# A change to a kernel

A Trainium2 kernel in Tile. Each change is traced through the code before it is run; then its result is given, and at the end why.

## The inputs

From the reference program:

~~~python
D_MODEL = 2048
BATCH = 1
SEQ = 256
DEPTH = 2
DEC_BATCH = 8
DEC_SEQ = 4
PAST_LEN = 2048
PAGE_SIZE = 128
S5_WIDTH = D_MODEL // 2
CONV_WIDTH = D_MODEL - S5_WIDTH
S5_GROUP_CH = 16
S5_GROUPS = S5_WIDTH // S5_GROUP_CH
S5_STATE = 64
IN_COLS = S5_WIDTH + 2 * CONV_WIDTH
CONV_K = 31
D_FF = (11 * D_MODEL) // 4
FFN_K = 3
PE_DIM = 256
LN_EPS = 1e-5
DT_MIN = 1e-3
DT_MAX = 1e-1
ALPHA = (2.0 * DEPTH) ** 0.25
BETA = (8.0 * DEPTH) ** -0.25
kernel_name = "hymba_s5_conformer_convffn_deepnorm_step"
~~~

The reference program's inputs, by name, type and shape:

~~~text
x_prompt: float32 [1, 256, 2048]
x_sample: float32 [8, 4, 2048]
state_s5_re: float32 [2, 8, 64, 64]
state_s5_im: float32 [2, 8, 64, 64]
cache_conv: float32 [2, 8, 30, 1024]
cache_ffn_conv: float32 [2, 8, 2, 11264]
p_prompt: float32 [2, 1, 256, 256]
p_sample: float32 [2, 8, 4, 256]
w_in: float32 [2, 2048, 3072]
s5_lam_re: float32 [2, 64, 64]
s5_lam_im: float32 [2, 64, 64]
s5_log_dt: float32 [2, 64]
s5_b_re: float32 [2, 64, 64, 16]
s5_b_im: float32 [2, 64, 64, 16]
s5_c_re: float32 [2, 64, 16, 64]
s5_c_im: float32 [2, 64, 16, 64]
s5_d: float32 [2, 64, 16]
s5_w_glu: float32 [2, 1024, 1024]
conv_w: float32 [2, 31, 1024]
conv_b: float32 [2, 1024]
conv_ln_g: float32 [2, 1024]
conv_ln_b: float32 [2, 1024]
w_out: float32 [2, 2048, 2048]
ln1_g: float32 [2, 2048]
ln1_b: float32 [2, 2048]
ffn_w_up: float32 [2, 2048, 11264]
ffn_conv_w: float32 [2, 3, 11264]
ffn_conv_b: float32 [2, 11264]
ffn_w_down: float32 [2, 5632, 2048]
ln2_g: float32 [2, 2048]
ln2_b: float32 [2, 2048]
pe_w: float32 [2, 256, 2048]
pe_w_gate: float32 [2, 2048, 2048]
ln3_g: float32 [2, 2048]
ln3_b: float32 [2, 2048]
~~~

## The kernel

This version passes the check below. Parts that the changes do not touch are left out, as marked.

~~~python
from contextlib import ExitStack
import concourse.bass as bass
import concourse.tile as tile
from concourse import mybir
from concourse.masks import make_identity
F32 = mybir.dt.float32
F32R = mybir.dt.float32r
I32 = mybir.dt.int32
AF = mybir.ActivationFunctionType
OP = mybir.AluOpType
P = 128
DM = 2048
KD = DM // P
SEQ = 256
NB = 8
NT = 4
TOK = SEQ + NB * NT
DEPTH = 2
GROUPS = 64
ST = 64
CIN = 16
NPAIR = GROUPS // 2
S5C = 8
CVC = 8
CK = 31
FF = 44
FH = (15, 15, 14)
PEK = 2
EPS = 1e-5
ALPHA = (2.0 * DEPTH) ** 0.25
CW = 30 + SEQ + 1
CS = CK - 1 + NT + 1
CBW = CW + NB * CS
STW = CBW - 3
EW = 2 + SEQ + NB * 6
TG = TOK // 3
STEP = 4
NCH = TOK // STEP
UB = 8
SB = 8
SPLIT_AHEAD = 2
# ... lines 42 to 56 stand in the diff
B_LAG = 6000.0
M0_LAG = 8000.0
L0_LAG = 4000.0
LOOK = 1
EARLY_LAG = 7000.0
EARLY_RATE = 0.5
EV_GAP = 10
NATIVE = 10
G_CUT = (32, 40, 64, 64)
U_AT = {1: [4], 2: [5], 3: [6], 4: [7]}
PRM = {}
_o = 0
for _n, _w in (("ln1_g", 16), ("ln1_b", 16), ("ln2_g", 16), ("ln2_b", 16),
               ("conv_b", 8), ("conv_ln_g", 8), ("conv_ln_b", 8), ("s5_d", 8),
               ("ffn_conv_w0", 88), ("ffn_conv_w1", 88), ("ffn_conv_w2", 88), ("ffn_conv_b", 88)):
    PRM[_n] = _o
    _o += _w
NPRM = _o
NMIX = PRM["ffn_conv_w0"]
EPARTS = ((0, 1), (2, 3, 4, 5), (6, 7), (8, 9), (10, 11, 12, 13), (14, 15))
def _order(mat, ms, ks, g):
    ms, ks = list(ms), list(ks)
    out = [(mat, k, m) for k in ks for m in ms[:g]]
    for m in ms[g:]:
        out += [(mat, k, m) for k in ks]
    return out
def layer_phases():
    ph = [("u0", _order("w_in", range(4), range(KD), 4))]
    for j in range(CVC):
        ph.append((f"p{j}", _order("w_in", [8 + j, 16 + j], range(KD), 0)))
        if j in U_AT:
            ph.append((f"v{j}", _order("w_in", U_AT[j], range(KD), 0)))
    ph.append(("g", _order("s5_w_glu", range(8), range(8), 4)))
    ph.append(("o", _order("w_out", range(KD), range(KD), 5)))
    for z, ms in enumerate(EPARTS[:3]):
        ph.append((f"e{z}", _order("pe_w", ms, range(PEK), 0)))
    j0 = 0
    for h, n in enumerate(FH):
        ms = [m for j in range(j0, j0 + n) for m in (j, FF + j)]
        ph.append((f"up{h}", _order("ffn_w_up", ms, range(KD), 5 if h == 0 else 0)))
        ks = list(range(j0, j0 + n))
        dn = [("ffn_w_down", k, m) for m in (0, 1) for k in ks[:-2]]
        dn += [("ffn_w_down", k, m) for m in (0, 1) for k in ks[-2:]]
        dn += _order("ffn_w_down", range(2, KD), ks, 0)
        ph.append((f"dn{h}", dn))
        j0 += n
    for z, ms in enumerate(EPARTS[3:]):
        ph.append((f"e{3 + z}", _order("pe_w", ms, range(PEK), 0)))
    ph.append(("pg", _order("pe_w_gate", range(KD), range(KD), 5)))
    return ph
PHASES = layer_phases()
NBLK = sum(len(b) for _, b in PHASES)
NUNIT = NBLK // UB
assert NUNIT * UB == NBLK
class Meter:
    def __init__(self, core, eng):
        self.core, self.eng = core, eng
    def __getattr__(self, name):
        f = getattr(self.eng, name)
        def call(out, *args, **kw):
# ... lines 117 to 123 stand in the diff
    def __init__(self, *t):
        self.t = t
    def __getitem__(self, ix):
        return self.t[ix[1]]
class Core:
# ... lines 129 to 137 stand in the diff
        self.lz, self.lz_n = None, 0
        self.pos = 0
        self.next_dma = 0
        self.next_hi = 0
        self.next_lo = 0
        self.raw = {}
        self.sub = {}
        self.nblk = DEPTH * NBLK
        self.early = {}
    def stream_dma(self, upto):
        upto = min(upto, self.nblk // UB - 1)
        while self.next_dma <= upto:
            u = self.next_dma
            t = self.wp.tile([P, UB * P], F32, tag="wraw", name="wraw", bufs=RAW_BUFS)
            self.nc.sync.dma_start(t, self.a["wts"][u])
            self.raw[u] = t
            self.next_dma += 1
    def stream_hi(self, upto):
        upto = min(upto, self.nblk // SB - 1)
        while self.next_hi <= upto:
            s = self.next_hi
            if s < NATIVE:
                self.stream_dma(s)
                self.sub[s] = [self.raw.pop(s)]
                self.next_hi += 1
                self.stream_dma(s + RAW_BUFS - 1)
                continue
            self.stream_dma(s + 1)
            hi = self.wp.tile([P, SB * P], F32R, tag="whi", name="whi", bufs=SUB_BUFS)
            self.nc.scalar.activation(hi, self.raw[s], AF.Copy)
            self.sub[s] = [hi]
            self.next_hi += 1
    def stream_lo(self, upto):
        upto = min(upto, self.nblk // SB - 1)
        while self.next_lo <= upto:
            s = self.next_lo
            self.stream_hi(s)
# ... lines 175 to 178 left out
            self.V.tensor_tensor(lo, self.raw.pop(s), self.sub[s][0].bitcast(F32), OP.subtract)
            self.sub[s].append(lo)
            self.next_lo += 1
            self.stream_dma(s + RAW_BUFS)
    def next_block(self):
        s, o = divmod(self.pos, SB)
        if o == 0:
            ahead = min(SPLIT_AHEAD, s)
            self.stream_hi(s + ahead + 1)
            self.stream_lo(s + ahead)
            self.sub.pop(s - 1, None)
        if o % TICK == 0:
            if s < NATIVE:
                self.need(2 * s + o // 4)
            self.tick()
        self.pos += 1
        return [w[:, o * P:(o + 1) * P] for w in self.sub[s]]
    def start(self, gen, rate):
        b = [gen, rate, 0.0]
        self.bg.append(b)
        return b
    def defer(self, n, fn):
        self.late.append([n, fn])
    def at(self, ns, fn):
        self.timed.append((self.pe_t + ns, fn))
    def run_timed(self, force=False):
        for x in list(self.timed):
            if force or x[0] <= self.pe_t:
                self.timed.remove(x)
                x[1]()
    def flush(self):
        while self.late:
            self.late.pop(0)[1]()
    def tick(self):
        for x in self.late:
            x[0] -= 1
        while self.late and self.late[0][0] <= 0:
# ... lines 216 to 225 stand in the diff
            b[2] = min(b[2] + b[1], 2 * b[1])
# ... lines 227 to 233 stand in the diff
            if b in self.bg:
                self.bg.remove(b)
            if b is self.scan:
                self.scan = None
# ... lines 238 to 244 stand in the diff
            self.step(b)
            self.run_timed(True)
    def among(self, gens):
        while gens:
            for g in list(gens):
                try:
                    x = next(g)
                except StopIteration:
                    gens.remove(g)
                    break
                if x is not None:
                    yield x
                    break
            else:
                yield None
    def pipeline(self, n, stages):
        last = max(d for d, _ in stages)
        for t in range(n + last):
            for d, f in stages:
                if 0 <= t - d < n:
                    f(t - d)
            if t >= last:
                yield
    def lazy(self, gen):
        self.lz, self.lz_n = gen, 0
    def need(self, k):
        while self.lz is not None and self.lz_n <= k + LOOK:
            try:
                next(self.lz)
                self.lz_n += 1
            except StopIteration:
                self.lz = None
    def acc_tile(self):
        while self.evq and self.evq[0][0] <= self.acc_n - 5:
            self.evict()
        self.acc_n += 1
        return self.ps.tile([P, 512], F32, tag="acc", name="acc", bufs=5)
    def evict(self):
        self.evq.pop(0)[1]()
        self.ev_pos = self.pos
    def sums(self, blocks):
        tot = {}
        for _, k, m in blocks:
            tot[m] = tot.get(m, 0) + 1
        return tot, {m: 0 for m in tot}, {}
    def run(self, blocks, xs, evac, sums=None, wide=False):
        nc = self.nc
        tot, seen, accs = sums or self.sums(blocks)
        k0, pend = blocks[0][1], []
        for _, k, m in blocks:
            if pend and k != k0:
                for out, w, xl in pend:
                    nc.tensor.matmul(out, w, xl, start=False, stop=False)
                pend = []
            w = self.next_block()
            if m not in accs:
                if wide and len(accs) == 4:
                    accs[m] = (1 << 30, self.ps.tile([P, 512], F32, tag="one", name="acc5", bufs=1))
                else:
                    t = self.acc_tile()
                    accs[m] = (self.acc_n, t)
            out = accs[m][1][:, :TOK]
            n = seen[m]
            first, last = n == 0, n == tot[m] - 1
            if len(w) == 1:
                self.pe_t += 485.0
# ... lines 311 to 317 stand in the diff
                    pend.append((out, w[0], xl))
                else:
                    nc.tensor.matmul(out, w[0], xl, start=False, stop=False)
                    nc.tensor.matmul(out, w[1], xh, start=False, stop=last)
            seen[m] += 1
            if last:
                a, t = accs.pop(m)
                self.evq.append((a, lambda m=m, t=t: evac(m, t[:, :TOK])))
            if self.evq and self.pos - self.ev_pos >= EV_GAP:
                self.evict()
        while self.evq:
            self.evict()
    def strips(self, out, w, x, start, stop):
        for b in range(4):
            c = slice(32 * b, 32 * b + 32)
            self.nc.tensor.matmul(out[c], w[:, c], x, start=start, stop=stop, tile_position=(0, 32 * b))
    def ln_begin(self, n):
        return {"n": n, "i": 0}
    def ln_tile(self, tag, bufs=1):
        return self.lp.tile([P, TOK], F32, tag=tag, name=tag, bufs=bufs)
    def ln_banks(self, st, n):
        if st["n"] != DM:
            return [self.acc_tile() for _ in range(n)]
        t = self.ps.tile([P, 2, 512], F32, tag="two", name="lnp", bufs=1)
        return [t[:, i] for i in range(n)]
    def ln_acc(self, st, v, last=False):
        nc = self.nc
        i = st["i"]
        st["i"] += 1
        if i == 0:
            def mean():
                cps = self.ln_banks(st, 1)[0]
                nc.tensor.matmul(cps[:, :TOK], self.ones_1, v, start=True, stop=True)
                st["c"], st["s1"], st["s2"] = self.ln_tile("ln_c"), self.ln_tile("ln_s1"), self.ln_tile("ln_s2")
                nc.scalar.activation(st["c"], cps[:, :TOK], AF.Copy, scale=1.0 / P)
                st["v0"] = v
# ... lines 354 to 372 left out
    def ln_pre(self, st, v, scale=1.0):
        def pre():
            st["pre"] = True
            self.V.scalar_tensor_tensor(v, v, scale, st["c"], op0=OP.mult, op1=OP.subtract)
        self.defer(3, pre)
    def ln_finish(self, st, fill=None, keep=False, subs=()):
# ... lines 379 to 402 left out
        def sub(n=1):
            while subs and n:
# ... lines 405 to 435 left out
        V.scalar_tensor_tensor(dg, self.ident[:TG, :TG].rearrange("p (o t) -> p o t", o=1).to_broadcast([TG, 3, TG]),
                               -1.0, y.rearrange("p (z o) -> p z o", o=1).to_broadcast([TG, 3, TG]),
# ... lines 438 to 441 left out
        if keep:
            for k, n in (("md", "ln_s1"), ("r", "ln_s2")):
                t = self.ln_tile(n)
                nc.scalar.activation(t, st[k], AF.Copy, scale=mul if k == "md" else 1.0)
# ... lines 446 to 453 left out
    def split_hi(self, k, src, scale=1.0):
        self.nc.scalar.activation(self.xh[k], src, AF.Copy, scale=scale)
    def split_lo(self, k, src, scale=1.0):
        if scale == 1.0:
            self.V.tensor_tensor(self.xl[k], src, self.xh[k].bitcast(F32), OP.subtract)
        else:
            self.V.scalar_tensor_tensor(self.xl[k], src, scale, self.xh[k].bitcast(F32),
                                                op0=OP.mult, op1=OP.subtract)
    def split_x(self, k, src, scale=1.0):
        self.split_hi(k, src, scale)
        self.split_lo(k, src, scale)
# ... lines 465 to 474 left out
    def ln_layer(self, st, which, fill=None):
        nc = self.nc
        early = 2 if which == 3 else 2
        self.ln_finish(st, fill, subs=[lambda m=m: self.ln_sub(st, self.x32[m]) for m in range(early)])
        gb = [(self.prm(f"ln{which}_g", m), self.prm(f"ln{which}_b", m)) for m in range(KD)]
        def norm(m):
            t = self.ln_scale(st, self.x32[m])
            g, b = gb[m]
            nc.scalar.activation(self.xh[m], t, AF.Identity, bias=b, scale=g)
            nc.scalar.activation(self.x32[m], t, AF.Identity, bias=b, scale=g)
        def low(m):
            self.V.tensor_tensor(self.xl[m], self.x32[m], self.xh[m].bitcast(F32), OP.subtract)
        self.lazy(self.pipeline(KD, ((2, norm), (3, low), (0, lambda m: m < early or self.ln_sub(st, self.x32[m])))))
# ... lines 488 to 490 left out
    def setup(self, mp):
        nc, a = self.nc, self.a
        C = DEPTH * NPAIR
        V = self.V
        room = [(self.stack_tile(mp).rearrange("p s w -> p (s w)"), 4 * STW // C)]
        room += [(self.sm[n].rearrange("p q i m -> p (q i m)"), k) for n, k in (("e", 16), ("o", 13))]
        used = [0]
        def tl(w=C):
            k = -(-w // C)
            while used[0] + k > room[0][1]:
# ... lines 501 to 529 left out
        thr = mp.tile([P, C], F32R, tag="yw", name="thr", bufs=1)
# ... lines 531 to 544 left out
        V.tensor_copy(self.fint, t1)
        sn, sh, cm, cs = tl(), tl(), tl(), tl()
        yield None
        nc.scalar.activation(sn, f, AF.Sin, scale=6.283185307179586)
        nc.scalar.activation(sh, f, AF.Sin, scale=3.141592653589793)
# ... lines 550 to 585 left out
        def cmul(o, x, y, n):
            w = [u[:, :n] for u in u1]
            y = [v.rearrange("p (k c) -> p k c", k=1).to_broadcast([P, n, C]) for v in y]
# ... lines 589 to 611 left out
        self.pe_t += 1700.0
        yield from self.wait(1500.0)
# ... lines 614 to 617 left out
    def wait(self, ns):
        t = self.pe_t + ns
        for _ in range(40):
            if self.pe_t >= t:
                return
            yield None
    def until(self, t):
        yield from self.wait(t - self.pe_t)
    def stack_tile(self, mp):
        return mp.tile([P, 4, STW], F32, tag="stack", name="stack", bufs=1)
    def s5_load(self, l, c, pool, eng, which):
        a = self.a
        if which == "b":
            bt = pool.tile([P, 4, 2, ST], F32, name="sbt", tag="sbt", bufs=1)
            eng.dma_start(bt, a["s5b"][l, c])
            return bt
        if which == "q":
            qb = pool.tile([P, 4, 2, ST], F32, name="sqb", tag="sqb", bufs=1)
            for q in range(4):
                w = self.qd[l * NPAIR + 4 * c + q].rearrange("s g w -> (s g) w")
                src = bass.AP(tensor=w.tensor, offset=w.offset, ap=[[P, 8], [0, CIN], [1, P]])
                eng.dma_start(qb[:, q].rearrange("p i s -> p (i s)"), src)
            return qb
        cc = pool.tile([P, 4, 2, CIN], F32, name="scc", tag="scc", bufs=1)
        eng.dma_start(cc, a["s5c"][l][:, 4 * c:4 * c + 4])
        bc = pool.tile([P, 4, 2, CIN], F32, name="sbc", tag="sbc", bufs=1)
        eng.dma_start(bc, a["s5bs"][l][:, 4 * c:4 * c + 4])
        return cc, bc
    def s5_into(self, m, bt, qb):
        V = self.V
        shp = [P, 4, 2, ST]
        V.tensor_tensor(m, qb, bt[:, :, 0:1].to_broadcast(shp), OP.mult)
        V.tensor_tensor(qb, qb, bt[:, :, 1:2].to_broadcast(shp), OP.mult)
# ... lines 651 to 654 left out
    def s5_out(self, l, c, cc, bc, pw, bs, work):
        nc, V = self.nc, self.V
        sl = slice(l * NPAIR + 4 * c, l * NPAIR + 4 * c + 4)
        shp = [P, 4, 4, 2 * CIN]
        m1, m2 = work(shp), work(shp)
        cb = cc.rearrange("p q i o -> p q (i o)").rearrange("p q (k w) -> p q k w", k=1).to_broadcast(shp)
        ap = [self.aP[:, i, :, sl].rearrange("p k q -> p q k").rearrange("p q (k o) -> p q k o", o=1)
              .to_broadcast(shp) for i in range(2)]
# ... lines 663 to 669 left out
        nc.scalar.activation(pw[:, :, 1, 0], cc[:, :, 1], AF.Copy, scale=-1.0)
        yield 1.0
        shp = [P, 4, 2 * CIN]
        s1, s2 = work(shp), work(shp)
        bb = bc.rearrange("p q i o -> p q (i o)")
        qq = [self.q[:, i, sl].rearrange("p (q o) -> p q o", o=1).to_broadcast(shp) for i in range(2)]
# ... lines 676 to 682 left out
    def s5_steps(self, bs, pw, kp):
        nc = self.nc
        kps = self.ps.tile([P, 512], F32, tag="one", name="kps", bufs=1)
        self.pe_t += 400.0
# ... lines 687 to 692 left out
        for g in range(2):
            nc.scalar.activation(kp[:, 3:7, g], kv, AF.Copy, scale=self.mask2[:, g:g + 1])
    def s5_early(self, l, pool):
        nc, V, eng = self.nc, self.V, self.nc.sync
        def once(n, shp):
            return pool.tile(shp, F32, name=n, tag=n, bufs=1)
        pw, bs, kp = once("pw", [P, 4, 2, 5, CIN]), once("bsm", [P, 4, 2, 2, CIN]), once("kp", [P, 7, 2, CIN])
# ... lines 700 to 703 left out
        nc.gpsimd.memset(kp[:, 0:3], 0.0)
        def work(shp):
            n = 1
            for d in shp[1:]:
                n *= d
            t = pool.tile([P, 512], F32, tag="sw", name="sw", bufs=3)[:, :n]
            if len(shp) == 3:
                return t.rearrange("p (a b) -> p a b", b=shp[2])
            return t.rearrange("p (a b c) -> p a b c", b=shp[2], c=shp[3])
        for c in range(S5C):
            bt, qb = [self.s5_load(l, c, pool, eng, w) for w in "bq"]
            cc, bc = self.s5_load(l, c, pool, eng, "o")
            yield 1.0
            yield from self.wait(EARLY_LAG)
            m = work([P, 4, 2, ST])
            yield from self.s5_into(m, bt, qb)
            ed, od, kd = [self.dp.tile(shp, F32, tag=f"{n}_d{c}", name=f"{n}_d{c}", bufs=1) for n, shp in (
                ("se", [P, 4, 2, ST]), ("so", [P, 4, 2, 4, CIN]), ("sk", [P, 7 * 2 * CIN]))]
            yield from self.wait(EARLY_LAG)
            eng.dma_start(ed, m)
            yield from self.s5_out(l, c, cc, bc, pw, bs, work)
            yield from self.wait(EARLY_LAG)
            self.s5_steps(bs, pw, kp)
            eng.dma_start(od, pw[:, :, :, 1:5])
            yield 1.0
            yield from self.wait(EARLY_LAG)
            k0 = kp[:, 3].rearrange("p g o -> p (g o)")
            V.scalar_tensor_tensor(k0, self.eye, sd[:, c:c + 1], k0, op0=OP.mult, op1=OP.add)
            yield 1.0
            yield from self.wait(EARLY_LAG)
            eng.dma_start(kd, kp.rearrange("p k g o -> p (k g o)"))
            self.early[c] = (ed, od, kd)
    def s5(self, l, mp):
        nc, a = self.nc, self.a
        V, G = self.V, nc.gpsimd
        N4 = 4 * NCH
        def once(n, shp):
            return mp.tile(shp, F32, name=n, tag=n, bufs=1)
# ... lines 742 to 748 left out
        kp = once("kp", [P, 7, 2, CIN])
# ... lines 750 to 755 left out
        def cols(c):
            return slice(l * NPAIR + 4 * c, l * NPAIR + 4 * c + 4)
        def work(shp):
            while finals:
                finals.pop(0)()
            n = 1
            for d in shp[1:]:
                n *= d
            t = mp.tile([P, 2 * N4], F32, tag="sw", name="sw", bufs=4)[:, :n]
            if len(shp) == 3:
                return t.rearrange("p (a b) -> p a b", b=shp[2])
            return t.rearrange("p (a b c) -> p a b c", b=shp[2], c=shp[3])
        def initial():
            hw = mp.tile([P, NPAIR, NB], F32, name="hw", tag="yw")
            shp = [P, NPAIR, NB]
            sl = slice(l * NPAIR, (l + 1) * NPAIR)
            ar, ai = [self.aP[:, i, 3, sl].rearrange("p (c o) -> p c o", o=1).to_broadcast(shp) for i in range(2)]
            fr, fi = fin[:, :, 0, 1:], fin[:, :, 1, 1:]
            G.tensor_tensor(fr, h0[:, :, 0], ar, OP.mult)
            G.tensor_tensor(hw, h0[:, :, 1], ai, OP.mult)
            G.tensor_tensor(fr, fr, hw, OP.subtract)
            G.tensor_tensor(fi, h0[:, :, 1], ar, OP.mult)
            G.tensor_tensor(hw, h0[:, :, 0], ai, OP.mult)
            G.tensor_tensor(fi, fi, hw, OP.add)
        def load_e(c, eng, bt=None):
            if early:
                e = mp.tile([P, 4, 2, ST], F32, name="sbt", tag="sbt", bufs=1)
                eng.dma_start(e, early[c][0])
                return (e,)
            bt = bt or self.s5_load(l, c, mp, eng, "b")
            return bt, self.s5_load(l, c, mp, eng, "q")
        def load_o(c, eng):
            if early:
                o = mp.tile([P, 4, 2, 4, CIN], F32, name="sqb", tag="sqb", bufs=1)
                eng.dma_start(o, early[c][1])
                return (o,)
            return self.s5_load(l, c, mp, eng, "o")
        def load_u(c):
            us = mp.tile([P, 4, NCH], F32, name="ust", tag="ust", bufs=2)
            d = self.u_d[c][0].rearrange("(q c) s n -> c q s n", q=4)
            for s in range(4):
                nc.sync.dma_start(us[32 * s:32 * s + 32], d[:, :, s])
            return us
        def make_e(c, bt, qb=None):
            m = bt
            if not early:
                m = work([P, 4, 2, ST])
                yield from self.s5_into(m, bt, qb)
            mf = m.rearrange("p q i s -> p (q i) s")
            ef = em.rearrange("p q i m -> p (q i) m")
            for g in range(2):
                nc.scalar.activation(ef[:, :, g * ST:(g + 1) * ST], mf, AF.Copy, scale=self.mask2[:, g:g + 1])
        def make_o(c, cc, bc=None):
            if early:
# ... lines 810 to 816 stand in the diff
                self.s5_steps(bs, pw, kp)
                self.at(PS_LAG + 500.0, lambda: state.update(k=False))
                yield None
                k0 = kp[:, 3].rearrange("p g o -> p (g o)")
                V.scalar_tensor_tensor(k0, self.eye, self.prm("s5_d", c), k0, op0=OP.mult, op1=OP.add)
                kd = self.dp.tile([P, 7 * 2 * CIN], F32, tag="k_d", name="k_d", bufs=2)
                G.dma_start(kd, kp.rearrange("p k g o -> p (k g o)"))
                pk = pw[:, :, :, 1:5]
            while state["p"] < c - 1:
                yield None
            of = om.rearrange("p q i (r g o) -> p (q i) r g o", g=2, o=CIN)
            pf = pk.rearrange("p q i k o -> p (q i) k o")
            for g in range(2):
                h = slice(g * ST, (g + 1) * ST)
                nc.scalar.activation(of[h, :, :, g], pf[h], AF.Copy)
            kw = kd.rearrange("(q c) w -> c q w", q=4)
            def back():
# ... lines 834 to 840 stand in the diff
            f = self.fint[:, cols(c)].rearrange("p (q o) -> p q o", o=1).to_broadcast(shp)
            n = self.tix.rearrange("p (o n) -> p o n", o=1).to_broadcast(shp)
            tv = tb.rearrange("p k (q n) -> p k q n", n=NCH)
            G.tensor_tensor(tv[:, 1], n, f, OP.mult)
            G.tensor_tensor(tb[:, 0], tb[:, 1], self.quart.to_broadcast([P, N4]), OP.add)
            m = self.mag[:, cols(c)].rearrange("p (q o) -> p q o", o=1).to_broadcast(shp)
            k = self.keep.rearrange("p (o n) -> p o n", o=1).to_broadcast(shp)
            for i in range(2):
                G.tensor_tensor(d0[:, i], k, m, OP.mult)
            f = tb.bitcast(F32)
            self.at(2500.0, lambda: nc.scalar.activation(f, tb, AF.Sin, scale=6.283185307179586 / 4294967296.0))
            return f
        def inject(us):
            v = self.ps.tile([P, 2, 512], F32, tag="two", name="bu", bufs=1)
            self.pe_t += 1000.0
            for q in range(4):
                for i in range(2):
                    self.strips(v[:, i, q * NCH:(q + 1) * NCH], em[:, q, i], us[:, q], True, True)
            return v
        def scan(c, v, tb):
            shp = [P, 2, N4]
            cosb, sinb = [tb[:, k:k + 1].to_broadcast(shp) for k in range(2)]
            A, B = work(shp), work(shp)
            V.tensor_tensor(A, v[:, :, :N4], cosb, OP.mult)
            V.tensor_tensor(B, v[:, :, :N4], sinb, OP.mult)
            yield 1.0
            V.tensor_tensor(A[:, 0], A[:, 0], B[:, 1], OP.add)
            V.tensor_tensor(A[:, 1], A[:, 1], B[:, 0], OP.subtract)
            yield 1.0
            Af = A.rearrange("p r t -> p (r t)")
            V.tensor_tensor_scan(Af, d0.rearrange("p r q n -> p (r q n)"), Af, 0.0, OP.mult, OP.add)
            yield 1.0
            V.tensor_tensor(B, A, cosb, OP.mult)
            yield 1.0
            V.tensor_tensor(A, A, sinb, OP.mult)
            yield 1.0
            Av, Bv = [t.rearrange("p r (q n) -> p r q n", n=NCH) for t in (A, B)]
            e = SEQ // STEP
            while state["p"] < c - 1:
                yield None
            for i in range(2):
                G.tensor_copy(H[:, i, :, e:], h0[:, 4 * c:4 * c + 4, i])
            V.tensor_tensor(H[:, 0, :, 1:e], Bv[:, 0, :, 0:e - 1], Av[:, 1, :, 0:e - 1], OP.subtract)
            V.tensor_tensor(H[:, 1, :, 1:e], Av[:, 0, :, 0:e - 1], Bv[:, 1, :, 0:e - 1], OP.add)
            yield 1.0
            def final():
                f = fin[:, 4 * c:4 * c + 4]
                G.tensor_tensor(f[:, :, 0, 0:1], Bv[:, 0, :, e - 1:e], Av[:, 1, :, e - 1:e], OP.subtract)
                G.tensor_tensor(f[:, :, 1, 0:1], Av[:, 0, :, e - 1:e], Bv[:, 1, :, e - 1:e], OP.add)
                for i in range(2):
                    G.tensor_tensor(f[:, :, i, 1:], f[:, :, i, 1:], Bv[:, i, :, e:], OP.add)
            finals.append(final)
        def project(c, us):
            y = self.ps.tile([P, 512], F32, tag="one", name="y", bufs=1)
            self.pe_t += 1500.0
            for q in range(4):
                o = y[:, q * NCH:(q + 1) * NCH]
                self.strips(o, tm[:, q], us[:, q], True, False)
                self.strips(o, om[:, q, 0], H[:, 0, q], False, False)
                self.strips(o, om[:, q, 1], H[:, 1, q], False, True)
            return y
        def gelu(c, y):
            y5 = mp.tile([P, N4], F32, tag="y5", name="y5", bufs=1)
            w = mp.tile([P, N4], F32, tag="yw", name="yw", bufs=1)
            nc.scalar.activation(w, y[:, :N4], AF.Square)
            nc.scalar.activation(y5, y[:, :N4], AF.Copy)
            self.at(PS_LAG + 1000.0, lambda: state.update(y=False))
            nc.scalar.activation(w, w, AF.Identity, bias=1.0, scale=0.044715)
# ... lines 909 to 915 stand in the diff
            dv = d.rearrange("(r c) q n -> c r q n", r=4)
            u = self.u32[c].rearrange("p (r n) -> p r n", r=4)
            def back():
                for q in range(4):
                    nc.sync.dma_start(u[32 * q:32 * q + 32], dv[:, :, q])
                self.gdone.append((c, self.pe_t + LOAD_LAG))
            self.at(BACK_LAG, back)
        early = self.early
        state = {"i": -1, "p": -1, "e": -1, "o": -1, "y": False, "k": False}
        finals = []
        def prep():
            if l == 0:
                yield from self.wait(Q_LAG)
            while l and not self.u_d:
                yield None
            ge = load_e(0, nc.gpsimd, bt0)
            yield from self.wait(L0_LAG if l == 0 else LOAD_LAG)
            go = go0
            for c in range(S5C):
# ... lines 935 to 941 stand in the diff
                if c + 1 < S5C:
                    go = load_o(c + 1, nc.sync)
                    while not nxt:
# ... lines 945 to 951 stand in the diff
            G.memset(om, 0.0)
            tb = tables(0)
            initial()
# ... lines 955 to 961 stand in the diff
                yield from scan(c, v, tb)
                if c + 1 < S5C:
                    tb = tables(c + 1)
                streams.insert(0, tail(c, us.pop(c)))
        def loads():
            for c in range(S5C):
                while c not in self.u_d or state["p"] < c - 2:
                    yield None
                yield from self.until(self.u_d[c][1])
# ... lines 971 to 977 stand in the diff
                yield None
            state["y"] = True
            y = project(c, us)
            state["p"] = c
# ... lines 982 to 994 stand in the diff
        yield from self.among(streams)
        nc.gpsimd.dma_start(a["fin"][l], fin)
    def mixer(self, l, ph):
        nc, a = self.nc, self.a
        V = self.V
        with self.tc.tile_pool(name="mx", bufs=1) as mp:
            self.u32 = [mp.tile([P, TOK], F32, name=f"u32_{c}", tag=f"u32_{c}") for c in range(S5C)]
            cvo = [mp.tile([P, TOK], F32, name=f"cvo_{c}", tag=f"cvo_{c}") for c in range(CVC)]
            self.u_d, self.gdone = {}, []
            scan = self.scan = self.start(self.s5(l, mp), 0.0)
            def ev_u(m, acc):
                t = self.u32[m].rearrange("p (s n) -> p s n", s=STEP)
                nc.scalar.activation(t, acc.rearrange("p (n s) -> p s n", s=STEP), AF.Copy)
                d = self.dp.tile([P, STEP, NCH], F32, tag=f"u_d{m}", name=f"u_d{m}", bufs=1)
                nc.gpsimd.dma_start(d, t)
                self.u_d[m] = (d, self.pe_t + U_LAG)
            self.run(ph["u0"], self.xs, ev_u)
            cst = self.ln_begin(CVC * P)
            stacks, cbuf = {}, {}
            def stack(j):
                cb, d = cbuf.pop(j)
                cw = mp.tile([P, 4, 8, 32], F32, tag="cw", name="cw", bufs=1)
                nc.gpsimd.dma_start(cw, a["convw"][l, j])
                out = self.stack_tile(mp)
                def back(eng):
                    for s in range(4):
                        eng.dma_start(out[32 * s:32 * s + 32], d[:, s:s + STW].rearrange("(b c) w -> c b w", b=4))
                back(nc.gpsimd if j < CVC - 1 else nc.sync)
                nc.gpsimd.dma_start(a["convo"][l, j], cb)
                stacks[j] = (out, cw)
            def window(t, b, off):
                w = t[:, b, off:off + (NB - 1) * CS + NT]
                return bass.AP(tensor=w.tensor, offset=w.offset, ap=[list(w.ap[0]), [CS, NB], [1, NT]])
            gsplit = set()
            def split_g(force=False, n=S5C):
                while n and self.gdone and (force or self.gdone[0][1] <= self.pe_t):
                    c = self.gdone.pop(0)[0]
                    self.split_x(8 + c, self.u32[c])
                    gsplit.add(c)
                    n -= 1
            def conv(j):
                st, cw = stacks.pop(j)
# ... lines 1037 to 1043 stand in the diff
                        nc.tensor.matmul(o[32 * b:32 * b + 32, :SEQ], cw[:, b, k], st[:, b, 4 * k:4 * k + SEQ],
                                         start=(k == 0), stop=False, tile_position=(0, 32 * b))
                    for b in range(4):
                        nc.tensor.matmul(o[32 * b:32 * b + 32, SEQ:TOK], cw[:, b, k], window(st, b, CW + 4 * k),
                                         start=False, stop=(k == 7), tile_position=(0, 32 * b))
                nc.scalar.activation(cvo[j], o[:, :TOK], AF.Identity, bias=self.prm("conv_b", j))
                self.ln_acc(cst, cvo[j], j == CVC - 1)
            for j in range(CVC):
                cb = mp.tile([P, CBW], F32, tag="cbuf", name="cbuf", bufs=1)
                nc.gpsimd.dma_start(cb, a["convi"][l, j])
                d = self.dp.tile([P, CBW], F32, tag="cb_d", name="cb_d", bufs=2)
                cbuf[j] = (cb, d)
                part = {}
                def ev(m, acc):
                    t = mp.tile([P, TOK], F32, tag="cvt", name="cvt", bufs=3)
                    if m < 16:
                        nc.scalar.activation(t, acc, AF.Copy, scale=0.5)
                        part["v"] = t
                        return
                    nc.scalar.activation(t, acc, AF.Tanh, scale=0.5)
                    v = part["v"]
                    def glu():
                        V.scalar_tensor_tensor(cb[:, 30:30 + SEQ], t[:, :SEQ], 1.0, v[:, :SEQ],
                                               op0=OP.add, op1=OP.mult)
                        new = cb[:, CW:].rearrange("p (b t) -> p b t", t=CS)[:, :, CK - 1:CK - 1 + NT]
                        V.scalar_tensor_tensor(new, t[:, SEQ:].rearrange("p (b t) -> p b t", t=NT), 1.0,
                                               v[:, SEQ:].rearrange("p (b t) -> p b t", t=NT),
                                               op0=OP.add, op1=OP.mult)
                        nc.gpsimd.dma_start(d, cb)
                        part["done"] = True
                    self.defer(2, glu)
                self.run(ph[f"p{j}"], self.xs, ev)
                if j:
                    conv(j - 1)
                while "done" not in part:
                    self.late.pop(0)[1]()
                stack(j)
                if j in U_AT:
                    self.run(ph[f"v{j}"], self.xs, ev_u)
            def xs_g(k):
                split_g()
                while k not in gsplit:
                    self.step(scan)
# ... lines 1087 to 1089 left out
            def ev_g(m, acc):
                t = mp.tile([P, TOK], F32, tag="cvt", name="gt", bufs=3)
                nc.scalar.activation(t, acc, AF.Tanh, scale=0.25)
                w = mp.tile([P, TOK], F32, tag="cvt", name="gt", bufs=3)
# ... lines 1094 to 1099 left out
            self.finish(scan)
# ... lines 1101 to 1107 left out
            def c_norm(j):
                t = self.ln_scale(cst, cvo[j])
                nc.scalar.activation(cvo[j], t, AF.Identity, bias=self.prm("conv_ln_b", j),
                                     scale=self.prm("conv_ln_g", j))
                nc.scalar.activation(t, cvo[j], AF.Tanh, scale=0.5)
# ... lines 1113 to 1120 left out
            self.load_p(l, mp)
# ... lines 1122 to 1125 left out
            def ev_o(m, acc):
                V.scalar_tensor_tensor(self.x32[m], self.x32[m], 1.0 if m == KD - 1 else ALPHA, acc,
                                       op0=OP.mult, op1=OP.add)
                self.ln_acc(st, self.x32[m], m == KD - 1)
                if m == 6:
                    self.ln_pre(st, self.x32[KD - 1], ALPHA)
            self.run(ph["o"], xs_o, ev_o, wide=True)
        return st
    def load_p(self, l, mp):
# ... lines 1135 to 1137 left out
        p32 = mp.tile([P, PEK, TOK], F32, name="p32", tag="sw", bufs=4)
# ... lines 1139 to 1141 left out
    def embed_part(self, ph, z, e):
        self.run(ph[f"e{z}"], lambda k: (self.phi[:, k], self.plo[:, k]),
                 lambda m, acc: self.nc.scalar.activation(e[m % 8], acc, AF.Copy, scale=0.5))
    def ffn(self, l, ph, st, e8):
        nc, a = self.nc, self.a
        V = self.V
        with self.tc.tile_pool(name="ff", bufs=1) as fp:
# ... lines 1149 to 1161 left out
            def ev_up(m, acc):
# ... lines 1163 to 1172 left out
                nc.scalar.activation(o[:, :w], e[:, 2:EW], AF.Identity,
                                     bias=self.prm("ffn_conv_b", m), scale=self.prm("ffn_conv_w2", m))
# ... lines 1175 to 1185 left out
                nc.scalar.activation(th[:, :w], g[:, :w], AF.Tanh, scale=0.5)
# ... lines 1187 to 1192 left out
                nc.scalar.activation(hh[i], h, AF.Copy, scale=0.5)
# ... lines 1194 to 1196 left out
            def ev_d0(m, acc):
                V.scalar_tensor_tensor(self.x32[m], self.x32[m], ALPHA, acc, op0=OP.mult, op1=OP.add)
            def ev_dn(m, acc):
                V.tensor_tensor(self.x32[m], self.x32[m], acc, OP.add)
                if last:
                    self.ln_acc(st, self.x32[m], m == KD - 1)
                    if m == 6:
                        self.ln_pre(st, self.x32[KD - 1])
# ... lines 1205 to 1222 left out
    def embed(self, l, ph, st, e8):
        nc, a = self.nc, self.a
        V = self.V
        with self.tc.tile_pool(name="pg", bufs=1) as ep:
# ... lines 1227 to 1230 left out
            def ev(m, acc):
                t = ep.tile([P, TOK], F32, tag="et", name="et", bufs=2)
                nc.scalar.activation(t, acc, AF.Tanh, scale=0.5)
                V.scalar_tensor_tensor(t, t, 1.0, e[m], op0=OP.add, op1=OP.mult)
                V.scalar_tensor_tensor(self.x32[m], self.x32[m], 1.0 if m == KD - 1 else ALPHA, t,
                                       op0=OP.mult, op1=OP.add)
                self.ln_acc(st3, self.x32[m], m == KD - 1)
                if m == 6:
                    self.ln_pre(st3, self.x32[KD - 1], ALPHA)
# ... lines 1240 to 1243 left out
        early = 0
        self.ln_finish(st3, subs=[lambda m=m: self.ln_sub(st3, self.x32[m]) for m in range(early)])
        def out(m):
            t = self.ln_scale(st3, self.x32[m])
            nc.scalar.activation(self.x32[m], t, AF.Identity, bias=self.prm("ln3_b", m), scale=self.prm("ln3_g", m))
            nc.sync.dma_start(a["y"][m], self.x32[m])
        for _ in self.pipeline(KD, ((0, lambda m: m < early or self.ln_sub(st3, self.x32[m])), (1, out))):
            pass
    def build(self):
        nc, tc, a = self.nc, self.tc, self.a
        ctx = self.ctx
        self.pp = ctx.enter_context(tc.tile_pool(name="pp", bufs=1))
# ... lines 1256 to 1260 left out
        self.x32 = [pp.tile([P, TOK], F32, name=f"x32_{k}") for k in range(KD)]
# ... lines 1262 to 1270 left out
        for k in range(KD):
            nc.sync.dma_start(self.x32[k], a["xt"][k])
# ... lines 1273 to 1288 left out
        self.lazy(self.pipeline(KD, ((0, lambda k: self.split_hi(k, self.x32[k])),
                                     (1, lambda k: self.split_lo(k, self.x32[k])))))
# ... lines 1291 to 1294 left out
        C = DEPTH * NPAIR
# ... lines 1296 to 1298 left out
        self.fint = pp.tile([P, C], I32, name="fint")
        self.qd = self.dp.tile([C, STEP, 2, P], F32, name="q_d")
        ph = dict(PHASES)
        for l in range(DEPTH):
# ... lines 1303 to 1306 left out
            with tc.tile_pool(name="e8", bufs=1) as ep:
# ... lines 1308 to 1399 left out
def kernel(**inputs):
    import concourse.bacc as _bacc
    from concourse.bass_utils import run_bass_kernel_spmd as _run
# ... lines 1403 to 1414 left out
~~~

## The check

Each version is built for the chip and then run in the instruction-level simulator with its race detector on. The run must end, and the outputs must be finite and agree with the reference within bounds. A version can fail by a data race, a semaphore race, a deadlock, NaN or inf, wrong values, a read of memory that it has not written, or a refusal by the build. The simulator fills memory that was never written with NaN and refuses most reads of bytes that still belong to an earlier tile. Tile gives a tile its slot at its first write; tiles of one tag take their slots in the order in which the code first writes them, while other ready work may be reordered; a deadlock over slots is found when the kernel is built.

## Change 1, to the kernel above

~~~diff
--- before.py
+++ after.py
@@ -42,15 +42,15 @@
 RAW_BUFS = 4
 SUB_BUFS = 5
 LO_BUFS = 4
-RATE = (1.05, 0.9)
-SETUP_RATE = 3
-BANK = 1400.0
+BACKLOG = 1600.0
+E_LAG = 2500.0
+K_LAG = 10000.0
+D_LAG = 1000.0
 TICK = 2
 U_LAG = 8000.0
 BACK_LAG = 7000.0
 LOAD_LAG = 8000.0
 PS_LAG = 1500.0
-PJ_LAG = 6000.0
 Q_LAG = 3000.0
 W1 = 8
 MEAN = 4
@@ -117,7 +117,8 @@
             n = 1
             for d in out.shape[1:]:
                 n *= d
-            self.core.dve_t += 70.0 + n / 0.96
+            cost = 150.0 + (2.1 if name == "tensor_tensor_scan" else 1.05) * n
+            self.core.dve_c = max(self.core.dve_c, self.core.pe_t) + cost
             return f(out, *args, **kw)
         return call
 class Pair:
@@ -129,9 +130,8 @@
     def __init__(self, tc, a, ctx):
         self.tc, self.nc, self.a, self.ctx = tc, tc.nc, a, ctx
         self.V = Meter(self, tc.nc.vector)
-        self.pe_t = self.pe_l = self.dve_t = 0.0
+        self.pe_t = self.dve_c = 0.0
         self.scan = None
-        self.rate = SETUP_RATE
         self.bg = []
         self.late, self.timed = [], []
         self.evq, self.ev_pos, self.acc_n = [], 0, 0
@@ -216,10 +216,8 @@
             self.late.pop(0)[1]()
         self.run_timed()
         if self.scan:
-            self.scan[2] = min(self.scan[2] + self.rate * (self.pe_t - self.pe_l), BANK)
-            while self.scan and self.scan[2] > 0 and self.step(self.scan):
+            while self.scan and self.dve_c - self.pe_t < BACKLOG and self.step(self.scan):
                 pass
-        self.pe_l = self.pe_t
         for b in list(self.bg):
             if b is self.scan:
                 continue
@@ -227,7 +225,6 @@
             while b[2] > 0 and self.step(b):
                 pass
     def step(self, b):
-        t = self.dve_t
         try:
             cost = next(b[0])
         except StopIteration:
@@ -238,7 +235,7 @@
             return False
         if cost is None:
             return False
-        b[2] -= self.dve_t - t if b is self.scan else cost
+        b[2] -= cost
         return True
     def finish(self, b):
         while b in self.bg:
@@ -311,7 +308,7 @@
                 nc.tensor.matmul(out, w[0], self.x32[k], start=first, stop=last)
             else:
                 xh, xl = xs(k)
-                self.pe_t += 369.0
+                self.pe_t += 400.0
                 nc.tensor.matmul(out, w[0], xh, start=first, stop=False)
                 if k == k0 and not last and (pend or not seen[m]):
                     nc.tensor.matmul(out, w[1], xh, start=False, stop=False)
@@ -810,7 +807,7 @@
                 kd, pk = early[c][2], cc
             else:
                 yield from self.s5_out(l, c, cc, bc, pw, bs, work)
-                yield from self.wait(PJ_LAG)
+                yield from self.until(self.dve_c + D_LAG)
                 while state["y"]:
                     yield None
                 state["k"] = True
@@ -834,7 +831,7 @@
                 for s in range(4):
                     nc.sync.dma_start(tm[32 * s:32 * s + 32], kw[:, :, (3 - s) * 32:(3 - s) * 32 + P])
                 self.at(LOAD_LAG, lambda: state.update(o=c))
-            self.at(2000.0 if early else BACK_LAG, back)
+            self.at(2000.0 if early else K_LAG, back)
         def tables(c):
             tb = mp.tile([P, 2, N4], I32, tag="stb", name="stb", bufs=1)
             shp = [P, 4, NCH]
@@ -909,7 +906,7 @@
             yield from self.wait(1500.0)
             V.tensor_tensor(w, w, y5, OP.mult)
             nc.scalar.activation(w, w, AF.Tanh, scale=0.7978845608028654)
-            yield from self.wait(1000.0)
+            yield from self.until(self.dve_c + D_LAG)
             V.scalar_tensor_tensor(w, w, 1.0, y5, op0=OP.add, op1=OP.mult)
             d = self.dp.tile([P, 4, NCH], F32, tag="y_d", name="y_d", bufs=2)
             G.dma_start(d, w.rearrange("p (q n) -> p q n", n=NCH))
@@ -935,7 +932,7 @@
                 while state["i"] < c - 1:
                     yield None
                 yield from make_e(c, *ge)
-                state["e"] = c
+                self.timed.append((self.dve_c + E_LAG, lambda c=c: state.update(e=c)))
                 if c + 1 < S5C:
                     self.at(B_LAG, lambda: nxt.append(load_e(c + 1, nc.sync)))
                 yield from make_o(c, *go)
@@ -945,7 +942,6 @@
                         yield None
                     ge = nxt.pop()
                     yield from self.wait(3000.0)
-            self.rate = RATE[l]
         def main():
             if l == 0:
                 yield from self.wait(M0_LAG)
@@ -955,7 +951,6 @@
             for c in range(S5C):
                 while c not in ready or state["e"] < c:
                     yield None
-                self.rate = RATE[l]
                 v = inject(us[c])
                 state["i"] = c
                 yield from self.wait(PS_LAG)
@@ -971,7 +966,7 @@
                 us[c] = load_u(c)
                 self.at(LOAD_LAG, lambda c=c: ready.add(c))
         def tail(c, us):
-            yield from self.wait(PJ_LAG)
+            yield from self.until(self.dve_c + D_LAG)
             while finals:
                 finals.pop(0)()
             while state["o"] < c or state["k"]:
@@ -982,13 +977,14 @@
             yield from self.wait(PS_LAG)
             yield from gelu(c, y)
         nxt = []
+        go0 = load_o(0, nc.gpsimd)
+        bt0 = None if early else self.s5_load(l, 0, mp, nc.gpsimd, "b")
+        if l:
+            G.tensor_copy(kp[:, 0, 0, 0:1], self.x32[0][:, 0:1])
         G.memset(bs, 0.0)
         G.memset(kp[:, 0:3], 0.0)
         G.memset(H[:, :, :, 0:1], 0.0)
-        go0 = load_o(0, nc.gpsimd)
-        bt0 = None if early else self.s5_load(l, 0, mp, nc.gpsimd, "b")
         if l == 0:
-            self.rate = SETUP_RATE
             yield from self.setup(mp)
         us, ready = {}, set()
         streams = [loads(), prep(), main()]
@@ -1037,7 +1033,7 @@
                 o = self.acc_tile()
                 for k in range(8):
                     self.tick()
-                    self.pe_t += 640.0
+                    self.pe_t += 500.0
                     if j == CVC - 2 and k >= 4:
                         split_g(n=1)
                     for b in range(4):
~~~

### Trace

1. The diff, hunk by hunk.
 - Constants: RATE, SETUP_RATE, BANK and PJ_LAG go; BACKLOG, E_LAG, K_LAG and D_LAG come in.
 - Meter: `dve_t` becomes `dve_c`, a modelled VectorE clock with a floor at `pe_t`.
 - `Core.__init__`: `pe_l`, `dve_t` and `rate` go.
 - `tick`: the scan is stepped while `dve_c - pe_t < BACKLOG`.
 - `step`: `b[2] -= cost` for every generator.
 - `run`: 369 becomes 400.
 - `make_o`: the wait before `s5_steps` (PSUM tag "one") becomes `until(dve_c + D_LAG)`; `back`, which writes `tm`, fires after K_LAG.
 - `gelu`: one wait changed (tags "yw", "y5").
 - `prep`: `state["e"]` is now set by a timed entry; `self.rate` lines go in `prep`, `main` and before setup.
 - `tail`: first wait changed.
 - s5 start: `load_o(0)` and the `s5_load` move before the memsets; a new GpSimd copy from `x32[0]` into `kp` when `l` is nonzero.
 - `conv`: 640 becomes 500.

2. Names. The printed lines using `self.rate`, `pe_l`, `dve_t`, RATE, SETUP_RATE, BANK or PJ_LAG are all among the removed ones. `name` in `cost` is the argument of `__getattr__`, closed over by `call`. `dve_c` is set in `__init__` before any metered call. Left-out lines are stated to be untouched; no printed line uses a dead name.

3. Can `tick` loop for ever at build? `while self.scan and self.dve_c - self.pe_t < BACKLOG and self.step(self.scan)` ends when `step` returns False, which happens on a None yield or on StopIteration; the latter sets `self.scan = None`. The generators are finite and wait by yielding None. A step with no VectorE work leaves `dve_c` alone, but there are finitely many. If the backlog stays high, no step is taken and `pe_t` advances with each block; `finish(scan)` then forces the rest. The tick loop terminates.

4. `until(self.dve_c + D_LAG)` calls `wait(t - pe_t)`, which returns after at most 40 None yields. When `dve_c` is below `pe_t`, the target may already be passed and the wait is empty. Neither case hangs. These waits only steer emission order; data dependences on tiles are tracked by Tile.

5. Can the delayed `state["e"]` stall `main`? At c=0, make_e(0) emits, an entry (dve_c + 2500, e=0) is appended, and `main` yields None until it fires. `run_timed` fires it when `pe_t` passes, and `finish` calls `run_timed(True)`. At a middle trip, c=4: make_e(4) needs `state["i"] >= 3`, so inject(3) is emitted, so e=3 fired already; entries cannot fire out of order. At c=7 the same holds. `c=c` binds at creation, so `prep` moving on cannot alter it. The `xs_g` loop has lines left out (1087 to 1089); `ready` and `o` already rest on timed entries there, so e adds no new kind of event.

6. Is `em` overwritten too early? `while state["i"] < c - 1` still precedes make_e(c), so inject(c-1)'s reads are traced before the write. Setting e later can only postpone inject(c). The older load lambda with unbound `c` is held by `while not nxt`, which keeps c fixed until it fires.

7. Tag "sw", four slots, layer 0: could a slot cycle form with PSUM tag "one"? The order to look at would be A and B of scan(c) first written before s5_out(c)'s tiles, with kps(c) ahead of y(c-1): A would need H freed by project(c-1), and y(c-1) would need kps(c)'s bank. `prep` stands before `main` in `streams`, and `among` restarts at the front after each non-None yield. After make_e(c), `prep` runs on into `make_o`, whose printed `s5_out` yields are 1.0. With e now fired later than before, scan(c) starts later still. So m1, m2, s1, s2 of c precede A and B of c on the printed lines.

8. The next overlap: s5_out(c+1) may interleave with scan(c). `prep` leaves make_o(c) only after `while state["p"] < c - 1`, so project(c-1) is already emitted, and the H writes of scan(c) wait on nothing behind s5_out(c+1). The deferred `final` reads A and B, needs only G and earlier V work, and `work` flushes `finals` before taking a tile. No cycle closes.

9. PSUM "one" between kps and y. `make_o` yields while `state["y"]`, then sets k; k clears PS_LAG + 500 later. `tail` yields while `state["o"] < c or state["k"]`. These flags survive the diff. `s5_steps` ends with the activations that read its bank, so kps's readers are emitted with it. The bank conflict the Trainium skill warns of under PSUM (two engines on one bank and quadrant) is serialised by Tile's tracking within a tile and by slot release between tiles.

10. K_LAG and `tm`. `back(c)` writes `tm` after make_o(c); `o=c` follows LOAD_LAG later; project(c) needs `o >= c`. make_o(c) passed `p >= c-1`, so project(c-1)'s `tm` reads are traced before. For DRAM tag `k_d`, kd(c) and kd(c+1) may coexist. kd(c+2) needs make_o(c+1) finished, hence `p >= c`, hence back(c) emitted. Three are never needed at once. `self.at` there runs inside make_o's own frame, so `c` is fixed.

11. `gelu` and "yw" with one slot. If gelu(c+1) is emitted while gelu(c) still waits, w(c+1)'s Square waits for w(c)'s last reader. That reader's data do not depend on the later tile. The reader of `y_d` is emitted by `back` after BACK_LAG; the order of gelu calls follows p.

12. The new copy. `kp[:, 0, 0, 0:1]` of a [128, 7, 2, 16] tile is [128, 1], and `self.x32[0][:, 0:1]` is [128, 1], both F32 in SBUF, so GpSimd may touch both. `x32[0]` was loaded in `build` from `a["xt"][0]`, and layer 1 comes long after, so the bytes are written. The value vanishes: `G.memset(kp[:, 0:3], 0.0)` covers index 0 next. The Trainium skill's GPSIMD page says consecutive Pool instructions are not a barrier between cores; here both write the same partitions, and Tile tracks the write after write in any case. In layer 1 with `early` filled, `kd` comes from `early[c][2]`, so `kp` is not even read.

13. Moved loads. `load_o(0)` fills scc and sbc (or sqb when early), and the `s5_load` fills sbt. The three memsets write `bs`, `kp` and H, different tags. Swapping them changes no producer. `early` and both functions are defined above this point.

14. `pe_t` steps of 400 and 500 alter when timed entries fire, not what they do; `defer` counts ticks and is unaffected.

15. Forecast: every changed wait is a pacing wait, and the handshakes by i, p, e, o, y and k remain. The riskiest new access is the copy from `x32[0]` into `kp`, closed by the memset of `kp[:, 0:3]`. The residual risk is an unseen interleaving of slots under the new pacing. A pass is expected.

Verdict before the run: it passes the check (chance of passing: 83 in 100).

### Result

The version produced NaN or inf.

~~~text
NonfiniteError: stb_17788 has 226 nan elements, 0.3065321180555555%
~~~

## Trying a fix

The message names one tile of tag `stb`: 226 / 0.003065321 gives 73728 elements, which is 128 x 2 x 288, the shape of `cosb` and `sinb`, the reads of `tb` in `scan`. `tables` fills it with int32 phases, and the `Sin` that turns them into floats is traced only by `self.at(2500.0, ...)`. Raw phases read through `f` can carry NaN exponents. With `e` and `ready` already set, `inject` adds 1000 to `pe_t` and `wait(PS_LAG)` adds 1500, the same deadline. `tick` calls `run_timed` once, before its steps; `s5_steps` (+400) or `project` (+1500) can then pass the deadline, and `main` traces `scan` before the `Sin`. The likely trigger is replacing PJ_LAG before `s5_steps` by `until(self.dve_c + D_LAG)`, with the new scan pacing; `tail` was changed alike. `scan` needs a handshake set by the `Sin` entry itself. Longer lags would still rest on pacing. The other printed timed producers have flags or queues.

~~~diff
--- before.py
+++ after.py
@@ -846,5 +846,8 @@
                 G.tensor_tensor(d0[:, i], k, m, OP.mult)
             f = tb.bitcast(F32)
-            self.at(2500.0, lambda: nc.scalar.activation(f, tb, AF.Sin, scale=6.283185307179586 / 4294967296.0))
+            def sine():
+                nc.scalar.activation(f, tb, AF.Sin, scale=6.283185307179586 / 4294967296.0)
+                state["t"] = c
+            self.at(2500.0, sine)
             return f
         def inject(us):
@@ -919,5 +922,5 @@
             self.at(BACK_LAG, back)
         early = self.early
-        state = {"i": -1, "p": -1, "e": -1, "o": -1, "y": False, "k": False}
+        state = {"i": -1, "p": -1, "e": -1, "o": -1, "t": -1, "y": False, "k": False}
         finals = []
         def prep():
@@ -955,4 +958,6 @@
                 state["i"] = c
                 yield from self.wait(PS_LAG)
+                while state["t"] < c:
+                    yield None
                 yield from scan(c, v, tb)
                 if c + 1 < S5C:
~~~

`scan(c)` can no longer be traced before the `Sin` of `tables(c)`, whatever advances `pe_t` inside a tick, so it reads floats. The entry is appended before `main` waits, and both `tick` and `finish` fire it, so the loop ends; `xs_g` already depends on such entries for `ready`. No tile or slot is added. PSUM tag `two` may be held slightly longer. What remains is a slot cycle or another ordering fault of the new pacing that the NaN hid. Chance of passing: 85 in 100.

The patched version passed the check.

The pass confirms that the scan read phases whose `Sin` had not been traced. It does not show which advance of `pe_t` ran past the deadline, and the patched version was not run on a chip. The flag cures the fault and keeps the new pacing. That `xs_g` is safe rests partly on left-out lines. No other printed place needs mending.

## Why change 1 failed

The rule is Tile's: it orders dependent accesses as they are traced, so a reader traced before its producer gets the older bytes. Before the change no flag protected these lines, only modelled time: `tail` waited `PJ_LAG` = 6000 after the scan before it could reach `project`, and `make_o` waited as long before `s5_steps`. A chip would multiply the same raw words, so it is harmed too (not run).

The trace in hindsight. Step 4 went wrong with "These waits only steer emission order; data dependences on tiles are tracked by Tile". Tracking cannot help where emission order itself puts a reader before a deferred writer. Step 4 had even noted that the new wait may be empty. Step 14's "alter when timed entries fire, not what they do" is true, but it did not ask whether a reader could be traced before an entry fires. Step 15's "the handshakes by i, p, e, o, y and k remain" was true, but none covers the sine. Its "every changed wait is a pacing wait" left out that pacing was all that kept the scan behind the sine. Step 7 followed the scan only for slots.

No step visited the `AF.Sin` entry in `tables`, whose first lines stood as context beside the K_LAG hunk. Listing every `self.at` that emits an instruction or a load and asking what its consumer tests shows the gap: `back` in `make_o` is covered by `o`, `back` in `gelu` by `gdone`, the load of the next `e` by `nxt`, the sine by nothing. A look for advances of `pe_t` inside generators then finds `setup`, `inject`, `s5_steps` and `project`. The copy of step 12, which step 15 called the riskiest new access, was indeed harmless: the patched version keeps it.

To carry over. When a change retimes a generator scheduler, list each instruction emitted through a timed callback and check that its reader tests a flag or a queue entry set with or after that emission. Where only a lag separates them, check every place that advances the modelled clock without running the callbacks, and every way in which a wait can return early, such as the limit of 40 yields in `wait`.
